# Deeper prefetch of the first-layer weight strips in the later super-blocks, with four extra strip slots in the shared SBUF arena

A Trainium2 kernel in Tile, reviewed for correctness before it was run.

## The reference

~~~python
import numpy as np
from scipy.special import erf
def setup_inputs():
    batch, m, k, h, n = 16, 512, 768, 3072, 768
    return {
        "x": np.random.randn(batch, m, k).astype(np.float32),
        "w1": np.random.randn(k, h).astype(np.float32),
        "b1": np.random.randn(h).astype(np.float32),
        "w2": np.random.randn(h, n).astype(np.float32),
    }
def reference(x: np.ndarray, w1: np.ndarray, b1: np.ndarray,
              w2: np.ndarray) -> np.ndarray:
    y = np.matmul(x, w1) + b1
    y = 0.5 * y * (1.0 + erf(y / np.sqrt(2.0)))
    return np.matmul(y, w2).astype(np.float32)
import numpy as _np_drawn
_drawn = setup_inputs
def setup_inputs():
    _np_drawn.random.seed(137043012)
    return _drawn()
~~~

## The kernel before

This version passed the check below.

Parts that the change does not touch are left out, as marked.

~~~python
from contextlib import ExitStack
import concourse.bass as bass
import concourse.tile as tile
from concourse import bass_utils, mybir
from concourse._compat import with_exitstack
from concourse.masks import make_identity
FP32 = mybir.dt.float32
F16 = mybir.dt.float16
P = 128
ADD = mybir.AluOpType.add
SUB = mybir.AluOpType.subtract
GELU = mybir.ActivationFunctionType.Gelu
PSUM = bass.MemoryType.PSUM
B11, B21, T1, B22, T3, T2, T4 = range(7)
RAW = {B11: (0, 0), T1: (0, 1), B21: (1, 0), B22: (1, 1)}
@with_exitstack
def kernel_body(
    ctx: ExitStack,
    tc: tile.TileContext,
    x: bass.AP,
    w1: bass.AP,
    b1: bass.AP,
    w2: bass.AP,
    out: bass.AP,
):
    nc = tc.nc
    B, M, K = x.shape
    H = w1.shape[1]
    N = w2.shape[1]
    R = B * M
    SB = 1024
    RH = SB // 2
    nsb = R // SB
    KQ = K // P // 2
    NH = H // P // 2
    N2 = N // 2
    NU = RH // P
    xr = x.rearrange("b (s p) k -> p (b s) k", p=P)
    orr = out.rearrange("b (s p) n -> p (b s) n", p=P)
    w1r = w1.rearrange("(kc p) c -> p kc c", p=P)
    w2r = w2.rearrange("(hc s p) n -> p s hc n", s=2, p=P)
    NQ = NH // 2
    N4 = N2 // 2
    FQ = 2 * N4
    wp = ctx.enter_context(tc.tile_pool(name="wp", bufs=1))
    pp = ctx.enter_context(tc.tile_pool(name="pp", bufs=1, space=PSUM))
    dp = ctx.enter_context(tc.tile_pool(name="dp", bufs=1, space=bass.MemoryType.DRAM))
    w1s = [dp.tile([P, 7 * KQ * P], F16, name=f"w1s{n}") for n in range(NH)]
    w2s = {(p, q): dp.tile([P, NQ, N4], F16, name=f"w2s{p}{q}")
           for p in range(1, 8) for q in range(1, 8)}
    ONE = 2
    WB = NQ * N4
    SBUFS = NH * RH
    LB = NQ * 2 * P
    RING = 10
    PAR = 2 * RH * N2 // P
    GR = 4 * NH * RH
    XT_N, XS_N = 4 * KQ * RH, 3 * KQ * RH
    WT_N = 7 * KQ * P
    W2_N = 2 * NH * N4
    GS_N = NH * P
    o_pw = 2 * GR
    o_wt = o_pw + 3 * 1024
    o_tmp = o_wt + 3 * WT_N
    o_x0 = o_tmp + 8 * RH
    o_x1 = o_x0 + W2_N + 2 * GS_N + W2_N
    o_w2 = o_x1 + XT_N + XS_N
    o_ring = o_wt + 2 * WT_N
    o_sum = o_ring + RING * WB
    o_lev = o_sum + 2 * SBUFS
    o_par = o_lev + 8 * LB
    assert XT_N + XS_N <= o_x1 - o_x0 and 2 * GS_N + PAR <= XT_N and W2_N <= XS_N
    assert 2 * XT_N + XS_N + 2 * WT_N + 3 * K <= GR
    arena = wp.tile([P, max(o_w2 + 4 * W2_N, o_par + 4 * PAR)], F16, name="arena")
    def cut(off, n, pattern=None, **dims):
        ap = arena[:, off:off + n]
        return ap.rearrange(pattern, **dims) if pattern else ap
    def halves(off):
        return [cut(off + h * (GR // 2), GR // 2, "p (c a r) -> p c a r", c=NH, a=2)
                for h in range(2)]
    Gs = [halves(0), halves(GR)]
    def g_of(sb):
        return Gs[min(sb, 1)]
    def xt_at(off):
        return cut(off, XT_N, "p (a c r) -> p a c r", a=2, c=2 * KQ)
    def xs_at(off):
        return [cut(off + k * (XS_N // 3), XS_N // 3, "p (c r) -> p c r", c=KQ)
                for k in range(3)]
    XTs = {0: xt_at(o_x0), 1: xt_at(o_x1)}
    XSs = {0: xs_at(o_x0 + XT_N), 1: xs_at(o_x1 + XT_N)}
    for sb in range(2, nsb):
        XTs[sb] = xt_at(sb % 2 * XT_N)
        XSs[sb] = xs_at(2 * XT_N)
    def wt_at(off):
        return cut(off, WT_N)
    def w1_raw(wt):
        return wt[:, 0:4 * KQ * P].rearrange("p (k c) -> p k c", c=2 * P)
    def w1_op(wt, slot):
        raw = wt[:, 0:4 * KQ * P].rearrange("p (a k b c) -> p a b k c", a=2, k=KQ, b=2)
        if slot in RAW:
            return raw[:, RAW[slot][0], RAW[slot][1]]
        return wt[:, slot * KQ * P:(slot + 1) * KQ * P].rearrange("p (k c) -> p k c", c=P)
    o_wt2 = 2 * XT_N + XS_N
    wt_own = [wt_at(o_wt + k * WT_N) for k in range(3)]
    W2P = 2 * W2_N
    o_far = [o_w2 + W2P, o_w2 + W2P + WT_N, o_w2 + W2P + 2 * WT_N, o_w2 + W2P - WT_N]
    slots = dict(enumerate([wt_at(o_wt + k * WT_N) for k in range(3)] + [wt_at(o) for o in o_far]))
    slots.update({7: slots[0], 8: slots[1], 9: slots[2], 10: slots[3], 11: slots[4]})
    wt_late = [wt_at(o_wt2), wt_at(o_wt2 + WT_N)] + wt_own[:2]
    xh_late = [cut(o_wt2 + 2 * WT_N + k * K, K) for k in range(3)]
    pws = [cut(o_pw + k * 1024, 1024).bitcast(FP32) for k in range(3)]
    ring = [cut(o_ring + k * WB, WB, "p (c n) -> p c n", c=NQ) for k in range(RING)]
    GA, GB = [cut(o_sum + k * SBUFS, SBUFS, "p (c r) -> p c r", c=NH) for k in range(2)]
    lev = [[cut(o_lev + (4 * b + k) * LB, LB, "p (c r) -> p c r", c=NQ) for k in range(4)]
           for b in range(2)]
    lev0 = [cut(o_par + PAR + k * LB, LB, "p (c r) -> p c r", c=NQ) for k in range(4)]
    par = [cut(o_par + k * PAR, PAR).bitcast(FP32).rearrange(
        "p (r t h n) -> p r t h n", r=2, t=2, h=2) for k in range(4)]
    def tmp_at(off):
        return cut(off, 4 * RH).bitcast(FP32).rearrange("p (a r) -> p a r", a=2)
    tmps = [tmp_at(o_par + 3 * k * PAR) for k in range(2)]
    tmps0 = [tmp_at(o_lev + 4 * k * RH) for k in range(2)]
    tmps1 = [tmp_at(o_tmp + 4 * k * RH) for k in range(2)]
    o_stage = o_wt + 2 * WT_N
    stage = [cut(o_stage + k * WB, WB, "p (c n) -> p c n", c=NQ)
             for k in range((o_x0 - o_stage) // WB)]
    w2rows = [cut(o_w2 + k * W2P, W2P, "p (c n) -> p c n", c=NH) for k in range(2)]
    w2v = {}
    for k, pair in enumerate(((B11, T3), (B21, B22))):
        for m, slot in enumerate(pair):
            w2v[slot] = w2rows[k][:, :, m * N2:(m + 1) * N2].rearrange("p c (h n) -> p h c n", h=2)
    for slot, off in ((T2, o_x0), (T1, o_x0 + W2_N + 2 * GS_N), (T4, o_x1 + XT_N)):
        w2v[slot] = cut(off, W2_N, "p (h c n) -> p h c n", h=2, c=NH)
    GS = [cut(o, GS_N, "p (c r) -> p c r", c=NH)
          for o in (o_x0 + W2_N, o_x0 + W2_N + GS_N, o_x1, o_x1 + GS_N)]
    osbs = [cut(o, PAR).bitcast(FP32).rearrange("p (a n) -> p a n", a=2)
            for o in (o_wt, o_x1 + 2 * GS_N)]
    par1, par4 = [cut(o, PAR).bitcast(FP32).rearrange("p (r t h n) -> p r t h n", r=2, t=2, h=2)
                  for o in (o_wt, o_x1 + 2 * GS_N)]
    par11 = cut(o_w2, W2P).bitcast(FP32).rearrange("p (c n) -> p c n", c=NH)[:, 0:8, 0:N4].rearrange(
        "p (r t h) n -> p r t h n", r=2, t=2)
    osbs1 = [cut(XT_N + k * PAR, PAR).bitcast(FP32).rearrange("p (a n) -> p a n", a=2)
             for k in range(2)]
    def lev_strip(c, r):
        return [Gs[0][k // 2][:, c:c + NQ, k % 2, r:r + 2 * P] for k in range(4)]
    b1t = wp.tile([P, 2 * NH], FP32, name="b1t")
    ident = wp.tile([P, P], F16, name="ident")
    bX = [pp.tile([P, 512], FP32, name=f"bX{k}") for k in range(2)]
    bY = [pp.tile([P, 512], FP32, name=f"bY{k}") for k in range(2)]
    bZ = pp.tile([P, 512], FP32, name="bZ")
    bW = pp.tile([P, 512], FP32, name="bW")
    bT = [pp.tile([P, 2 * KQ, P], F16, name=f"bT{k}") for k in range(2)]
    with tc.manual_schedule():
        soon, queue, late, slow = [], [], [], []
        def tt(o, a, b, op):
            nc.vector.tensor_tensor(out=o, in0=a, in1=b, op=op)
        def later(n, f, q=None):
            (queue if q is None else q).append((70 + n * 0.52, f))
        def sums(ns):
            for q in (soon, queue):
                while q and ns >= q[0][0] * 0.6:
                    ns -= q[0][0]
                    q.pop(0)[1]()
        def flush(q):
            while q:
                q.pop(0)[1]()
        wts = {}
        def hi_of(n):
            sb, k = divmod(n, NH)
            return k if sb < ONE else k // 2 + NQ * (k % 2)
        def load_wt(n):
            hi = hi_of(n)
            if n >= NH:
                wts[n] = wt_late[n % 4]
                nc.sync.dma_start(out=wts[n], in_=w1s[hi][:])
                return
            wts[n] = slots[n]
            nc.gpsimd.dma_start(out=w1_raw(wts[n]), in_=w1r[:, :, 2 * hi * P:2 * (hi + 1) * P])
        def keep(n):
            nc.sync.dma_start(out=w1s[hi_of(n)][:], in_=wts[n])
        def prep_wt(n):
            o = {s: w1_op(wts[n], s) for s in range(7)}
            for d, a, b in ((T3, B22, T1), (T1, T1, B11), (T2, B22, T1), (T4, B21, T2)):
                later(KQ * P, lambda d=d, a=a, b=b: tt(o[d], o[a], o[b], SUB), soon)
        def load_w2(k, c0, c1):
            nc.gpsimd.dma_start(out=w2rows[k][:, c0:c1, :], in_=w2r[:, k, c0:c1, :])
        W2C = 3
        def prep_w2(d, c, q):
            a, b = {T1: (T3, B11), T2: (B22, T1), T3: (B22, T3), T4: (B21, T2)}[d]
            o = [w2v[s][:, :, c:c + W2C, :] for s in (d, a, b)]
            later(2 * W2C * N4, lambda: tt(*o, SUB), q)
        SLOT = {1: B11, 2: B21, 3: B22, 4: T4, 5: T1, 6: T2, 7: T3}
        staged = [0]
        puts, raws = [], []
        def quarters(p):
            w = w2v[SLOT[p]]
            return w[:, 0, 0:NQ, :], w[:, 1, 0:NQ, :], w[:, 0, NQ:NH, :], w[:, 1, NQ:NH, :]
        def split_w2(p, t=None, q=None):
            b11, b12, b21, b22 = quarters(p)
            def put(q, src):
                nc.sync.dma_start(out=w2s[p, q][:], in_=src)
            if t is None:
                t = {n: stage[(staged[0] + k) % len(stage)] for k, n in enumerate((7, 5, 6, 4))}
                staged[0] += 4
            for n, a, b in ((7, b22, b12), (5, b12, b11), (6, b22, t[5]), (4, b21, t[6])):
                def f(n=n, a=a, b=b):
                    tt(t[n], a, b, SUB)
                    puts.append(lambda: put(n, t[n]))
                later(WB, f, slow if q is None else q)
            return t
        def raw_w2(p):
            b11, _, b21, b22 = quarters(p)
            for n, b in ((1, b11), (2, b21), (3, b22)):
                raws.append(lambda p=p, n=n, b=b: nc.sync.dma_start(out=w2s[p, n][:], in_=b))
        ORDER = (1, 6, 2, 7, 5, 4, 3)
        w2_order = [(ORDER[0], q) for q in (1, 2, 5, 6)]
        for i in range(1, 8):
            for d, q in ((0, 1), (1, 7), (0, 5), (1, 3), (0, 6), (1, 4), (0, 2)):
                if 0 <= i - d < 7:
                    w2_order.append((ORDER[i - d], q))
        w2_at = {pq: n for n, pq in enumerate(w2_order)}
        def ring_of(sb, n):
            return ring[((sb - ONE) * 49 + n) % RING]
        def load_ring(sb, n):
            if n < 49 and sb < nsb:
                nc.sync.dma_start(out=ring_of(sb, n), in_=w2s[w2_order[n]][:])
        xhs = {}
        def xh_of(sb, t):
            if sb < ONE:
                return cut(sb * GR + GR // 2 + t * K, K)
            return xh_late[t % 3]
        def load_x(sb, t):
            xhs[t] = xh_of(sb, t)
            nc.gpsimd.dma_start(out=xhs[t], in_=xr[:, sb * 8 + t, :])
        def xT_of(sb, t):
            return XTs[sb][:, t // NU, :, (t % NU) * P:(t % NU + 1) * P]
        def transpose_dma(sb, t):
            nc.sync.dma_start_transpose(out=xT_of(sb, t), in_=xhs[t])
        def copy_halves(out, in_):
            for c in (slice(0, KQ), slice(KQ, 2 * KQ)):
                nc.scalar.copy(out=out[:, c, :], in_=in_[:, c, :])
        def transpose_pe(sb, t, copy=nc.scalar.copy):
            for kc in range(2 * KQ):
                nc.tensor.transpose(out=bT[t % 2][:, kc, :], in_=xhs[t][:, kc * P:(kc + 1) * P],
                                    identity=ident[:])
            copy(out=xT_of(sb, t), in_=bT[t % 2][:])
        def blocks(sb):
            XT = XTs[sb]
            return [XT[:, a, c:c + KQ, :] for a in range(2) for c in (0, KQ)]
        def x_sums(sb, q, r=slice(0, RH), ks=range(4)):
            A11, A12, A21, A22 = [a[:, :, r] for a in blocks(sb)]
            S1, S2, S4 = [a[:, :, r] for a in XSs[sb]]
            n = KQ * len(range(RH)[r])
            ops = ((S1, A21, A22, ADD), (S2, S1, A11, SUB), (A21, A11, A21, SUB), (S4, A12, S2, SUB))
            for k in ks:
                later(n, lambda k=k: tt(*ops[k]), q)
        def g_sum(k, U, c0=0, c1=NH, q=None):
            G1, G2 = g_of(U // NU)
            r = slice(U % NU * P, (U % NU + 1) * P)
            g11, g21 = G1[:, c0:c1, 0, r], G1[:, c0:c1, 1, r]
            g12, g22 = G2[:, c0:c1, 0, r], G2[:, c0:c1, 1, r]
            s = [t[:, c0:c1, :] for t in GS]
            a, b, op = ((g21, g22, ADD), (s[0], g11, SUB), (g11, g21, SUB), (g12, s[1], SUB))[k]
            later((c1 - c0) * P, lambda: tt(s[k], a, b, op), q)
        G1, G2 = Gs[1]
        OPERAND = {1: G1[:, :, 0, :], 2: G2[:, :, 0, :], 3: GB, 4: G2[:, :, 1, :],
                   5: GA, 6: GB, 7: G1[:, :, 1, :]}
        def half_sums(c, ks=(0, 1, 2)):
            g11, g21, g22 = G1[:, c, 0, :], G1[:, c, 1, :], G2[:, c, 1, :]
            n = len(range(NH)[c]) * RH
            for k in ks:
                o, a, b, op = ((GA[:, c, :], g21, g22, ADD), (GB[:, c, :], GA[:, c, :], g11, SUB),
                               (g21, g11, g21, SUB))[k]
                later(n, lambda o=o, a=a, b=b, op=op: tt(o, a, b, op))
        def s4_sum(r, h):
            c, rr = slice(h * NQ, (h + 1) * NQ), slice(r * 2 * P, (r + 1) * 2 * P)
            later(NQ * 2 * P, lambda: tt(GB[:, c, rr], G2[:, c, 0, rr], GB[:, c, rr], SUB))
        def lev_of(i):
            return lev[(i - 1) % 2] if i else lev0
        def lev_sums(i, c0=0, c1=NQ, ks=(0, 1, 2, 3), q=None, p=None, levs=None):
            A = OPERAND[ORDER[i] if p is None else p]
            a11, a12 = A[:, c0:c1, 0:2 * P], A[:, NQ + c0:NQ + c1, 0:2 * P]
            a21, a22 = A[:, c0:c1, 2 * P:RH], A[:, NQ + c0:NQ + c1, 2 * P:RH]
            s = [t[:, c0:c1, :] for t in (lev_of(i) if levs is None else levs)]
            for k in ks:
                a, b, op = ((a21, a22, ADD), (s[0], a11, SUB), (a11, a21, SUB),
                            (a12, s[1], SUB))[k]
                later((c1 - c0) * 2 * P, lambda k=k, a=a, b=b, op=op: tt(s[k], a, b, op), q)
        class Unit1:
            F = RH
            C = KQ
            def __init__(self, g, sb, k):
                self.g, self.sb, self.k = g, sb, k
                self.hi = hi_of(sb * NH + k)
                self.wt = wts[k if sb < ONE else sb * NH + k]
                self.G = g_of(sb)
                self.XS = XSs[sb]
# ... lines 298 to 305 left out
            def alloc(self):
                self.tmp = (tmps1 if self.sb < ONE else
                            tmps0 if self.sb > ONE and self.k < 4 else tmps)[self.g % 2]
            def c12(self):
                return self.tmp[:, 0, :]
# ... lines 311 to 320 left out
        class Unit2:
            F = N2
            C = NH
            def __init__(self, g, sb, u):
                self.g, self.sb, self.u = g, sb, u
                self.lean = sb > 0
                self.o = (osbs1 if self.lean else osbs)[u % 2]
            def mm(self, p, dst, first, c0, c1):
                if self.lean and p in (1, 2, 4):
# ... lines 330 to 348 left out
            def right_done(self):
                c0 = N2 if self.lean else 0
                nc.sync.dma_start(out=orr[:, self.sb * 8 + self.u, c0:N], in_=self.o[:, 0, c0:N])
            def left_done(self, row, bank):
                if self.lean and row == 0:
                    return
                if self.lean:
                    tt(self.o[:, 1, 0:N2], bank[:, 0:N2], self.rows(par4), ADD)
                else:
                    nc.scalar.copy(out=self.o[:, row, 0:N2], in_=bank[:, 0:N2])
                if row == 1:
# ... lines 360 to 362 left out
        class Unit3:
            F = FQ
            C = 2 * NQ
            def __init__(self, g, sb, i):
# ... lines 367 to 369 left out
                add, dst = {1: (None, 0), 6: (0, 1), 2: (0, 0), 7: (1, 2), 5: (None, 3),
                            3: (1, 1), 4: (2, 0)}[self.p]
                self.add = None if add is None else par[add]
                self.dst = par[dst]
                self.alloc = lambda: None
            def mm(self, q, dst, first, c0, c1, ts=(0, 1)):
                A = OPERAND[self.p]
# ... lines 377 to 407 left out
            def store(self, r):
                bottom, right = {2: (0, 0), 3: (0, 1), 4: (1, 0), 5: (1, 1)}[self.p]
                s0 = self.sb * 8 + bottom * NU + 2 * r
                eng = nc.sync if self.sb + 1 == nsb and self.p != 2 else nc.gpsimd
                eng.dma_start(out=orr[:, s0:s0 + 2, right * N2:(right + 1) * N2],
                              in_=self.dst[:, r].rearrange("p t h n -> p t (h n)"))
# ... lines 414 to 420 left out
            def left_done(self, row, bank):
                o = self.quarter(self.dst, row, 0)
                if self.add is None:
                    nc.scalar.copy(out=o, in_=self.bank(bank))
                else:
                    nc.vector.tensor_tensor(out=o, in0=self.bank(bank),
                                            in1=self.quarter(self.add, row, 0), op=ADD)
                if row == 1:
                    self.finish()
            def finish(self):
                if not self.ends and self.p in (2, 3, 4):
                    self.store(0)
                    self.store(1)
# ... lines 434 to 440 left out
        class UnitH(Unit3):
            def __init__(self, g, sb, m):
# ... lines 443 to 445 left out
                self.w.update({1: b11, 2: b21, 3: b22})
                self.add = par1 if self.p == 2 else None
                self.dst = {1: par1, 4: par4, 2: par11}[self.p]
                self.alloc = lambda: None
# ... lines 450 to 468 left out
        HYBRID = (1, 4, 2)
# ... lines 470 to 480 left out
        def add_c22(u):
            w = u.pw[0]
            if isinstance(u, Unit3):
                nc.vector.tensor_tensor(out=u.c22(), in0=u.bank(bY[u.g % 2]), in1=u.bank(w), op=ADD)
            else:
                nc.vector.tensor_tensor(out=u.c22(), in0=bY[u.g % 2][:, 0:u.F],
                                        in1=w[:, 0:u.F], op=ADD)
# ... lines 488 to 493 left out
        def p5(u):
# ... lines 495 to 497 left out
            u.pw = [w, w]
            if isinstance(u, Unit3) and u.add is not None:
                u.pw[0] = pws[2]
                nc.vector.tensor_tensor(out=u.bank(u.pw[0]), in0=u.bank(bW),
                                        in1=u.quarter(u.add, 1, 1), op=ADD)
        def p3(u):
            u.mm(3, bZ, False, 0, u.C)
            w = u.pw[1]
            if isinstance(u, Unit3):
                nc.vector.tensor_tensor(out=u.c12(), in0=u.bank(bZ), in1=u.bank(w), op=ADD)
                if u.ends:
                    u.store(0)
            else:
                nc.vector.tensor_tensor(out=u.c12(), in0=bZ[:, 0:u.F], in1=w[:, 0:u.F], op=ADD)
        def p4(u):
# ... lines 513 to 517 left out
        def p6(u):
            u.mm(6, bY[u.g % 2], False, 0, u.C)
            on_act = isinstance(u, Unit3) or (isinstance(u, Unit2) and u.lean) or (isinstance(u, Unit1) and u.sb >= ONE and u.g % 2)
            if isinstance(u, Unit3) and u.add is not None:
                nc.vector.tensor_tensor(out=u.bank(bZ), in0=u.bank(bY[u.g % 2]),
                                        in1=u.quarter(u.add, 0, 1), op=ADD)
            elif on_act:
                nc.scalar.copy(out=bZ[:, 0:u.F], in_=bY[u.g % 2][:, 0:u.F])
            else:
                nc.vector.tensor_copy(out=bZ[:, 0:u.F], in_=bY[u.g % 2][:, 0:u.F])
        def p2(u):
# ... lines 529 to 531 left out
        def period(i, j, fill):
# ... lines 533 to 557 left out
            fill(1)
            if i and not lean:
                p5(i)
            fill(2)
# ... lines 562 to 580 left out
        for t in range(4):
            nc.sync.dma_start(out=xf[:, t, :], in_=xr[:, t, :])
        wts[0] = slots[0]
        for half in range(2):
            r = slice(half * KQ, (half + 1) * KQ)
# ... lines 586 to 592 left out
        nc.gpsimd.tensor_copy(out=xh_of(0, 4)[:, 0:1], in_=xf[:, 0, 0:1])
        load_wt(1)
        for t in range(4, 8):
            load_x(0, t)
        for n in range(2, 4):
            load_wt(n)
        def spin(n):
            for k in range(n):
# ... lines 601 to 603 left out
        for t in range(4):
            xhs[t] = xh_of(0, t)
            nc.vector.tensor_copy(out=xhs[t], in_=xf[:, t, :])
            transpose_pe(0, t, copy_halves if t == 3 else nc.scalar.copy)
            if t == 0:
                nc.tensor.transpose(out=bW[:, 0:2 * NH], in_=bf, identity=idf[0:2 * NH, 0:2 * NH])
                nc.scalar.copy(out=b1t[:], in_=bW[:, 0:2 * NH])
            spin(2)
        for r, c in ((slice(0, KQ), slice(0, P)), (slice(0, KQ), slice(P, 2 * P)),
                     (slice(KQ, 2 * KQ), slice(0, 2 * P))):
            nc.vector.tensor_copy(out=w1_raw(wts[0])[:, r, c], in_=wf[:, r, c])
        banks = {(0, 0): (bX[0], bY[0]), (1, 0): (bX[1], bY[1]),
                 (0, 1): (bW, bZ), (1, 1): (bX[1], bY[1])}
        def plain(n, row, side, half, r=slice(0, RH)):
            slot = ((B11, T1), (B21, B22))[half][side]
            for c in range(KQ):
                nc.tensor.matmul(out=banks[n, row][side][:, r], lhsT=w1_op(wts[n], slot)[:, c, :],
                                 rhs=blocks(0)[2 * row + half][:, c, r],
                                 start=half == 0 and c == 0 and r.start == 0,
# ... lines 623 to 645 left out
        plain(0, 1, 1, 1, top)
        for side in range(2):
            for half in range(2):
                plain(1, 1, side, half, top)
        x_sums(0, soon, top, (0, 1))
        x_sums(0, soon, bottom, (0, 1))
        flush(soon)
        for side in range(2):
            for half in range(2):
                plain(0, 1, side, half, bottom)
            plain_done(0, 1, side)
        plain(1, 1, 0, 0, bottom)
        plain(1, 1, 0, 1, bottom)
        plain_done(1, 1, 0)
        plain(1, 1, 1, 0, bottom)
        prep_wt(2)
        last = [soon.pop()]
        for k in (2, 3):
            for r in (top, bottom):
                x_sums(0, soon, r, (k,))
        flush(soon)
        soon += last
        seq = ([(0, k) for k in range(7)] +
               [(1, 0), (1, 1), (1, 2), (0, 7), (1, 3), (0, 8), (1, 4), (0, 9), (1, 6), (0, 10), (0, 11),
                (1, 5), (1, 10), (1, 11), (1, 7), (1, 8), (1, 9)])
        at = {u: n for n, u in enumerate(seq)}
        over = {7: 0, 8: 1, 9: 2, 10: 3, 11: 4}
        def load_next_x(sb, ts):
            for t in ts:
                load_x(sb, t)
        w2_at_pos = {8: (0, 0, 2), 9: (0, 2, 4), 11: (0, 4, 6), 13: (0, 6, 8),
                     at[1, 6] + 1: (0, 8, 10), at[1, 6] + 2: (0, 10, 12),
                     at[1, 5] + 1: (1, 7, 12), at[1, 10] + 1: (1, 0, 3), at[1, 11] + 1: (1, 3, 7)}
        def loads_a(pos):
            if pos == 0:
                load_wt(4)
                load_next_x(1, (0, 4, 1, 5))
                load_wt(5)
                load_next_x(1, (2, 6, 3, 7))
                load_wt(6)
            for n in range(7, NH):
                if pos == at[1, over[n]] + 1:
                    load_wt(n)
            if pos in w2_at_pos:
                load_w2(*w2_at_pos[pos])
        X1_PE = (3, 7)
        def transposes_a(pos):
            for t in (pos - 1, pos + 3):
                if t not in X1_PE:
                    transpose_dma(1, t)
        def fill_a(pos, slot):
            if pos == 2 and slot == 1:
                plain(1, 1, 1, 1, bottom)
                plain_done(1, 1, 1)
            if pos == at[1, 0] - 2 and slot in (2, 5):
                transpose_pe(1, X1_PE[slot // 3])
            if slot == (1 if pos < at[1, 0] else 4) and pos + 1 < len(seq) and seq[pos + 1][0] == 0:
                prep_wt(seq[pos + 1][1])
            if slot == 4:
                if pos in (3, 6):
                    prep_wt(pos // 6)
                for m, c in ((21, 9), (22, 0), (23, 3), (23, 6)):
                    if pos == m:
                        prep_w2(T2, c, queue)
                        prep_w2(T3, c, late if m == 23 else queue)
                if pos == 23:
                    for c in range(0, NH, W2C):
                        prep_w2(T4, c, late)
            if slot == 1:
                if pos in (at[1, 0] - 2, at[1, 0] - 1):
                    h = pos - at[1, 0] + 2
                    x_sums(1, soon, slice(h * RH // 2, (h + 1) * RH // 2))
                if pos == at[0, NH - 1] + 2:
                    for c in range(0, NH, W2C):
                        prep_w2(T1, c, queue)
                    for k in (0, 1):
                        g_sum(k, 0)
            if pos > at[0, NH - 1]:
                if slot in (1, 4):
                    sums((0, 1100, 0, 0, 1500)[slot])
            elif slot in (1, 2, 4, 5):
                sums((0, 600, 300, 0, 600, 300)[slot])
            if slot == 5:
                loads_a(pos)
                if pos < 5:
                    transposes_a(pos)
                for n in {at[1, 0]: (0, 2, 3, 4, 6, 5), at[1, 1]: (1,)}.get(
                        pos, seq[pos][1:] if pos > at[1, 6] and seq[pos][0] and seq[pos][1] > 6 else ()):
                    keep(n)
            if slot == 6:
                flush(soon)
        def fill_mm1(sb, k, slot):
            n = sb * NH + k
            if sb > ONE and k in (0, 1) and slot == 2:
                units3[5].c22_sum(k)
            if slot == 1:
                if k in (6, 10):
                    lev_sums(0, *((0, 3) if k == 6 else (3, 5)), q=soon)
                elif k >= 3 and k % 2 == 1:
                    m = (k - 3) // 2
                    half_sums(slice(m, m + NQ + 1, NQ), (0, 1, 2) if m < 4 else (0, 1))
                    if k == 9:
                        lev_sums(1, 0, 3)
                        lev_sums(2, 0, 3)
                sums(500)
            if slot == 4:
                sums(1500)
            if slot == 5:
                sums(500)
            if slot == 3 and sb + 1 < nsb:
                if 1 <= k < 9:
                    load_x(sb + 1, k - 1)
                if 3 <= k < 11:
                    transpose_dma(sb + 1, k - 3)
            if slot == 5:
                if k + 3 < NH and n + 3 not in wts:
                    load_wt(n + 3)
                if k >= 3:
                    for m in range(2 * (k - 3), min(2 * (k - 2), RING)):
                        load_ring(sb, m)
            if slot == 6:
                flush(soon)
        def drain(slot):
            while puts:
                puts.pop(0)()
            if slot > 1:
                for f in raws[:2]:
                    f()
                del raws[:2]
        def fill_mm2_one(sb, U, slot):
            if slot == 1:
                flush(queue)
                g_sum(2, U, q=soon)
                if U == 0:
                    g_sum(3, U, q=soon)
                flush(soon)
                if U == 0:
                    for p in (1, 2, 3, 5, 6, 7, 4):
                        raw_w2(p)
                    for p in (5, 6, 7, 3):
                        split_w2(p)
                    hyb_w[1] = split_w2(1)
            drain(slot)
            if slot == 2:
                soon.extend(late)
                late.clear()
                if U + 1 < NU:
                    g_sum(0, U + 1, q=soon)
            if slot == 3 and U > 0:
                g_sum(3, U, q=soon)
            if slot == 4 and U + 1 < NU:
                g_sum(1, U + 1, q=soon)
            if U + 1 == NU and slot == 2:
                lev_sums(None, p=HYBRID[0], levs=hyb_lev[0])
            if slot > 1:
                sums(1200)
            if slow and (U and slot > 1 or slot > 4):
                slow.pop(0)[1]()
                if slow and slot == 6:
                    slow.pop(0)[1]()
            if slot == 6 and U + 1 == NU:
                flush(slow)
                flush(queue)
        def fill_hyb(sb, m, slot):
            drain(slot)
            if m == 0 and slot == 1:
                o = (o_x0 + W2_N, o_x0 + W2_N + WB, o_wt + PAR, o_wt + PAR + WB)
                hyb_w[4] = split_w2(4, dict(zip((5, 6, 7, 4), map(wb_at, o))), queue)
                lev_sums(None, p=HYBRID[1], levs=hyb_lev[1])
            if m == 1 and slot == 1:
                lev_sums(None, p=HYBRID[2], levs=hyb_lev[2])
                o = (o_x1, o_x1 + WB)
                hyb_w[2] = split_w2(2, dict(zip((5, 6, 7, 4), [wb_at(k) for k in o] +
                                                [stage[staged[0] % len(stage)], hyb_w[1][7]])), queue)
            if m == 2 and slot == 2:
                for k in (0, 1):
                    g_sum(k, NU)
            if slot > 0:
                sums(1200)
            if slot == 6:
                flush(queue)
                if m == 2:
                    load_next_x(2, range(3))
        def fill_lean(sb, k, slot):
            U = NU + k
            drain(slot)
            if slot == 1:
                flush(queue)
                g_sum(2, U, q=soon)
                flush(soon)
            if slot == 2 and k + 1 < NU:
                g_sum(0, U + 1, q=soon)
            if slot == 3:
                g_sum(3, U, q=soon)
            if slot == 4 and k + 1 < NU:
                g_sum(1, U + 1, q=soon)
            if slot > 1:
                sums(1200)
            if k == 0 and slot == 6:
                for t in range(3):
                    transpose_dma(2, t)
                load_next_x(2, range(3, 6))
            if k == 1 and slot == 2:
                for n in range(2):
                    load_wt(2 * NH + n)
            if k == 1 and slot == 4:
                for t in range(3, 6):
                    transpose_dma(2, t)
                load_next_x(2, range(6, 8))
            if k == 2 and slot == 4:
                for t in range(6, 8):
                    transpose_dma(2, t)
            if k == 3 and slot == 4:
                x_sums(2, soon)
            if k == 3 and slot == 5:
                for n in (2, 3):
                    load_wt(2 * NH + n)
            if slot == 6 and k == NU - 1:
                flush(soon)
                flush(queue)
                drain(slot)
        def fill_mm2_two(sb, k, slot):
            if k == 0:
                if slot == 1:
                    lev_sums(0, NQ - 1, NQ, (0, 1), soon)
                    flush(soon)
                    lev_sums(0, NQ - 1, NQ, (2, 3), soon)
                    half_sums(slice(NQ - 1, NQ), (0, 1))
                    lev_sums(1, 3, NQ - 1)
                if slot == 6:
                    flush(queue)
                    half_sums(slice(NH - 1, NH), (0, 1))
# ... lines 878 to 902 left out
            if sb + 1 < nsb:
                if k in (0, 5, 6) and slot == 6:
                    load_wt((sb + 1) * NH + max(k - 4, 0))
                if k == 6 and slot == 1:
                    x_sums(sb + 1, queue)
# ... lines 908 to 915 left out
        for g, (kind, sb, k) in enumerate(units):
# ... lines 917 to 922 left out
            if g < len(seq):
                period(cur, prev, lambda slot: fill_a(g, slot))
            else:
                f = {Unit1: fill_mm1, Unit2: fill_lean if sb else fill_mm2_one, UnitH: fill_hyb,
                     Unit3: fill_mm2_two}[kind]
                period(cur, prev, lambda slot: f(sb, k, slot))
            prev = cur
        period(None, prev, lambda slot: None)
_INS = ['x', 'w1', 'b1', 'w2']
_OUTS = [((16, 512, 768), 'float32')]
def kernel(**inputs):
# ... lines 934 to 940 left out
    for name in _INS:
# ... lines 942 to 945 left out
        args.append(nc.dram_tensor(f"in_{name}_dram", a.shape, _mybir.dt.from_np(a.dtype), kind="ExternalInput").ap())
    for i, (shape, dtype) in enumerate(_OUTS):
        dt = _mybir.dt.from_np(_np.dtype(dtype))
        args.append(nc.dram_tensor(f"out_{i}_dram", shape, dt, kind="ExternalOutput").ap())
# ... lines 950 to 955 left out
~~~

## The change

From super-block 2 on, the seven prepared operands of each first-layer strip come back from the DRAM scratch `w1s`, and until now only four SBUF slots held them, so each strip was fetched three units ahead. The change adds four slots, `wt_far`, in the part of the arena that holds the second-level sums `lev`, which are only written late in the first-layer phase. Strips 4 to 7 go there and the others stay in `wt_late`. The loads can then be issued in the first five units, well ahead of use and before the ring loads and X transposes crowd the sync queue.

~~~diff
--- before.py
+++ after.py
@@ -106,8 +106,9 @@
     o_far = [o_w2 + W2P, o_w2 + W2P + WT_N, o_w2 + W2P + 2 * WT_N, o_w2 + W2P - WT_N]
     slots = dict(enumerate([wt_at(o_wt + k * WT_N) for k in range(3)] + [wt_at(o) for o in o_far]))
     slots.update({7: slots[0], 8: slots[1], 9: slots[2], 10: slots[3], 11: slots[4]})
     wt_late = [wt_at(o_wt2), wt_at(o_wt2 + WT_N)] + wt_own[:2]
+    wt_far = [wt_at(o_lev + k * WT_N) for k in range(4)]
     xh_late = [cut(o_wt2 + 2 * WT_N + k * K, K) for k in range(3)]
     pws = [cut(o_pw + k * 1024, 1024).bitcast(FP32) for k in range(3)]
     ring = [cut(o_ring + k * WB, WB, "p (c n) -> p c n", c=NQ) for k in range(RING)]
     GA, GB = [cut(o_sum + k * SBUFS, SBUFS, "p (c r) -> p c r", c=NH) for k in range(2)]
@@ -170,9 +171,10 @@
             return k if sb < ONE else k // 2 + NQ * (k % 2)
         def load_wt(n):
             hi = hi_of(n)
             if n >= NH:
-                wts[n] = wt_late[n % 4]
+                k = n % NH
+                wts[n] = wt_far[k - 4] if 4 <= k < 8 else wt_late[k % 4]
                 nc.sync.dma_start(out=wts[n], in_=w1s[hi][:])
                 return
             wts[n] = slots[n]
             nc.gpsimd.dma_start(out=w1_raw(wts[n]), in_=w1r[:, :, 2 * hi * P:2 * (hi + 1) * P])
@@ -757,10 +759,11 @@
                     load_x(sb + 1, k - 1)
                 if 3 <= k < 11:
                     transpose_dma(sb + 1, k - 3)
             if slot == 5:
-                if k + 3 < NH and n + 3 not in wts:
-                    load_wt(n + 3)
+                for m in {0: (3, 4), 1: (5, 6, 8), 2: (7, 9), 3: (10,), 4: (11,)}.get(k, ()):
+                    if sb * NH + m not in wts:
+                        load_wt(sb * NH + m)
                 if k >= 3:
                     for m in range(2 * (k - 3), min(2 * (k - 2), RING)):
                         load_ring(sb, m)
             if slot == 6:
~~~

## The check

The check is the build for the chip, then a run in the instruction-level simulator with its race detector on. The run must end, and the outputs must be finite and agree with the reference within bounds. The ways it can end:

A. it passes
B. a data race: two accesses to the same memory (SBUF, PSUM or DRAM) that nothing orders, a PSUM bank conflict among them
C. a semaphore race: a wait that different increments can meet, or an increment or clear that is not ordered with a wait and can change what the wait sees
D. deadlock or hang: instructions wait on each other for ever, whether the build finds the cycle, the simulator stops, or the run times out
E. NaN or inf turns up in an output or on the way
F. wrong values: finite, but they differ from the reference by more than the check allows
G. a read of memory that was never written or still holds another tile's data, or an access out of bounds
H. the build refuses the kernel: no space, an operand or instruction that the hardware rules do not allow, or a check of the builder such as low-precision accumulation
I. the chip stops the program with an error

## The review, before the run

All large buffers are slices of the single tile `arena`, and no semaphore is written by hand. Dependencies therefore follow program order over overlapping slices. The danger is not an unordered access but an ordered overwrite of data that is still needed.

**Offsets, in f16 elements.** `o_pw`=49152, `o_wt`=52224, `o_ring`=57600, `o_sum`=69120, `o_lev`=81408, `o_par`=93696, arena end 105984. WT_N=2688.
- `wt_far[0]` is 81408..84096 and `wt_far[1]` is 84096..86784.
- `wt_far[2]` is 86784..89472 and `wt_far[3]` is 89472..92160.
- All four end before `o_par`, so there is no out-of-bounds access and no extra space.

**Rotation of `wt_late`.** Strips 8, 9, 10 and 11 reuse slots 0 to 3 and load at slot 5 of units 1, 2, 3 and 4. Strip 8 replaces strip 0 one unit after unit 0. The old code had the same margin: `load_wt(n + 3)` in unit k refilled the slot of unit k-1. Safe.

**Load coverage.** The dictionary covers strips 3 to 11. Strips 0 to 2 come from `fill_mm2_two`, and strips 0 to 3 of super-block 2 from `fill_lean`. The `not in wts` guard avoids repeats. Every strip is loaded before its unit is built.

**`lev` sums against `wt_far`.** In the first-layer phase `lev_sums(1, 0, 3)` and `lev_sums(2, 0, 3)` are queued at k == 9, after unit 7 has used its strip. `lev0` lies at 96768 and up, outside the region. The last Unit3 reads `lev[1]` (87552 and up) during period 0. `wt_far[2]`, which reaches into it, loads only in period 1. Safe.

**Super-block 2, period 0.** `wt_far[0]` also overlaps `par4` (79744..82816), which the last lean Unit2 still uses as the previous unit, and `w2v[T4]` (82816..87424). The load is at slot 5; whether the `par4` read precedes it depends on lines left out of `period`. Doubtful, but not needed for the verdict.

**`tmps0` against `wt_far`: the least trustworthy place.** `tmps0 = [cut(o_lev + 4 * k * RH, ...)]` gives 81408..83456 and 83456..85504. `alloc` is unchanged: `tmps0 if self.sb > ONE and self.k < 4 else tmps`. So in super-blocks 3 to 7, units 0 to 3 keep their fp32 results in the region that now holds strips 4 and 5.
- Strip 4 loads at slot 5 of unit 0 into 81408..84096. Strip 5 loads at slot 5 of unit 1 into 84096..86784.
- Units 1 and 2 then run `nc.vector.tensor_tensor(out=u.c12(), ...)`, and `c12()` is `self.tmp[:, 0, :]`. One parity writes 81408..82432, the other 83456..84480. Both finish before unit 4 multiplies with strip 4.
- Nothing reloads the strip. Tile orders the DMA and the VectorE write, so the race detector sees an ordered overwrite.
- The load may also replace unit 0's own temporary before it is consumed.

Super-block 2 escapes this collision because `sb > ONE` is false there, with ONE = 2.

**What the damage looks like.** Strip 4 is read as f16, but its bytes are now fp32 sums of accumulated products. The low half-word of each is close to random mantissa bits. About 1 in 32 such half-words has an all-ones f16 exponent, which is NaN or inf. Roughly 512 fp32 values per partition on 128 partitions make thousands of them in the stationary operand. The matmuls, the Gelu output and the second layer then carry NaN into the output rows of super-block 3 onward.

**Deadlock and build.** Every new wait points to earlier program order, and the sync queue runs in that order. Shapes and dtypes of the strips are unchanged. No PSUM bank use changes.

A 3%, B 4%, C 1%, D 3%, E 74%, F 12%, G 1%, H 1%, I 1%.

Forecast: E

## The result

The version produced NaN or inf.

~~~text
NonfiniteError: the PE array's copy of I-3393's weights has 239 nan elements, 1.458740234375%
~~~

## The repair

A later version passed the same check. Against the failing version:

~~~diff
--- before.py
+++ after.py
@@ -101,19 +101,20 @@
             return raw[:, RAW[slot][0], RAW[slot][1]]
         return wt[:, slot * KQ * P:(slot + 1) * KQ * P].rearrange("p (k c) -> p k c", c=P)
     o_wt2 = 2 * XT_N + XS_N
     wt_own = [wt_at(o_wt + k * WT_N) for k in range(3)]
     W2P = 2 * W2_N
     o_far = [o_w2 + W2P, o_w2 + W2P + WT_N, o_w2 + W2P + 2 * WT_N, o_w2 + W2P - WT_N]
     slots = dict(enumerate([wt_at(o_wt + k * WT_N) for k in range(3)] + [wt_at(o) for o in o_far]))
     slots.update({7: slots[0], 8: slots[1], 9: slots[2], 10: slots[3], 11: slots[4]})
     wt_late = [wt_at(o_wt2), wt_at(o_wt2 + WT_N)] + wt_own[:2]
-    wt_far = [wt_at(o_lev + k * WT_N) for k in range(4)]
+    wt_far = [wt_at(o_lev + 8 * RH + k * WT_N) for k in range(3)]
+    assert 8 * RH + 3 * WT_N <= 8 * LB
     xh_late = [cut(o_wt2 + 2 * WT_N + k * K, K) for k in range(3)]
     pws = [cut(o_pw + k * 1024, 1024).bitcast(FP32) for k in range(3)]
     ring = [cut(o_ring + k * WB, WB, "p (c n) -> p c n", c=NQ) for k in range(RING)]
     GA, GB = [cut(o_sum + k * SBUFS, SBUFS, "p (c r) -> p c r", c=NH) for k in range(2)]
     lev = [[cut(o_lev + (4 * b + k) * LB, LB, "p (c r) -> p c r", c=NQ) for k in range(4)]
            for b in range(2)]
     lev0 = [cut(o_par + PAR + k * LB, LB, "p (c r) -> p c r", c=NQ) for k in range(4)]
     par = [cut(o_par + k * PAR, PAR).bitcast(FP32).rearrange(
         "p (r t h n) -> p r t h n", r=2, t=2, h=2) for k in range(4)]
@@ -166,20 +167,20 @@
             while q:
                 q.pop(0)[1]()
         wts = {}
         def hi_of(n):
             sb, k = divmod(n, NH)
             return k if sb < ONE else k // 2 + NQ * (k % 2)
         def load_wt(n):
             hi = hi_of(n)
             if n >= NH:
-                k = n % NH
-                wts[n] = wt_far[k - 4] if 4 <= k < 8 else wt_late[k % 4]
+                sb, k = divmod(n, NH)
+                wts[n] = wt_far[k - 4] if 4 <= k < 7 else wt_late[(sb + 2 + k - 7 * (k > 6)) % 4]
                 nc.sync.dma_start(out=wts[n], in_=w1s[hi][:])
                 return
             wts[n] = slots[n]
             nc.gpsimd.dma_start(out=w1_raw(wts[n]), in_=w1r[:, :, 2 * hi * P:2 * (hi + 1) * P])
         def keep(n):
             nc.sync.dma_start(out=w1s[hi_of(n)][:], in_=wts[n])
         def prep_wt(n):
             o = {s: w1_op(wts[n], s) for s in range(7)}
             for d, a, b in ((T3, B22, T1), (T1, T1, B11), (T2, B22, T1), (T4, B21, T2)):
@@ -754,19 +755,19 @@
                 sums(1500)
             if slot == 5:
                 sums(500)
             if slot == 3 and sb + 1 < nsb:
                 if 1 <= k < 9:
                     load_x(sb + 1, k - 1)
                 if 3 <= k < 11:
                     transpose_dma(sb + 1, k - 3)
             if slot == 5:
-                for m in {0: (3, 4), 1: (5, 6, 8), 2: (7, 9), 3: (10,), 4: (11,)}.get(k, ()):
+                for m in {0: (3, 4), 1: (5, 6, 7), 2: (8,), 3: (9,), 4: (10,), 8: (11,)}.get(k, ()):
                     if sb * NH + m not in wts:
                         load_wt(sb * NH + m)
                 if k >= 3:
                     for m in range(2 * (k - 3), min(2 * (k - 2), RING)):
                         load_ring(sb, m)
             if slot == 6:
                 flush(soon)
         def drain(slot):
             while puts:
~~~

## Which parts matter

Each of these was run through the same check:

- only the part of the repair at lines 110 to 110 (from `wt_far = [wt_at(o_lev + k * WT_N) for k in range(4)]`) of the failing version: was refused by the build ("IndexError: list index out of range /   line 575, in period: fill(5) /   line 932, in <lambda>: period(cur, prev, lambda slot: f(sb, k, slot))")
- only the part of the repair at lines 175 to 176 (from `k = n % NH`) of the failing version: produced NaN or inf, as before
- only the part of the repair at lines 763 to 763 (from `for m in {0: (3, 4), 1: (5, 6, 8), 2: (7, 9), 3: (10,), 4: (11,)}.get(`) of the failing version: produced NaN or inf, as before
- the repair without its part at lines 110 to 110 (from `wt_far = [wt_at(o_lev + k * WT_N) for k in range(4)]`) of the failing version: produced NaN or inf, as before
- the repair without its part at lines 175 to 176 (from `k = n % NH`) of the failing version: was refused by the build ("IndexError: list index out of range /   line 575, in period: fill(5) /   line 932, in <lambda>: period(cur, prev, lambda slot: f(sb, k, slot))")
- the repair without its part at lines 763 to 763 (from `for m in {0: (3, 4), 1: (5, 6, 8), 2: (7, 9), 3: (10,), 4: (11,)}.get(`) of the failing version: gave wrong values ("output 0 (16, 512, 768): relative error 8.666e-01 (under 2e-2 is asked for); farthest at (5, 454, 328): -6077.31640625 for 339.1386413574219")

## Why

The fault lies in the new line `wt_far = [wt_at(o_lev + k * WT_N) for k in range(4)]` together with an unchanged one, `tmps0 = [tmp_at(o_lev + 4 * k * RH) for k in range(2)]`: two temporaries in a region that also starts at `o_lev`. In f16 elements `o_lev` is 81408. `tmps0` covers 81408..83456 and 83456..85504. `wt_far[0]` is 81408..84096 and `wt_far[1]` is 84096..86784.

`alloc` picks `tmps0 if self.sb > ONE and self.k < 4`. With `ONE = 2`, units 0 to 3 of super-blocks 3 to 7 therefore keep fp32 results there.

The order within such a super-block is this.
- Strip 4 is loaded at slot 5 of unit 0, and strip 5 at slot 5 of unit 1.
- Units 1 and 2 have opposite `g % 2`, so one of them writes `tmps0[0]` after strip 4 has landed. Its `c12()` is `self.tmp[:, 0, :]`, 81408..82432.
- Nothing loads strip 4 again. Unit 4 then takes fp32 bytes as f16 weights. Strip 5 loses its front in the same way to `tmps0[1]`.

Each access is ordered after the previous one, so there is no race to report.

The message fits by number. A weight block has 128 × 128 = 16384 elements, and 239 of them is 1.458740234375%. If a block is wholly fp32, half its f16 elements are low half-words with nearly random bits. One in 32 of those 8192 has an all-ones exponent, about 256, nearly all NaN. High half-words of moderate fp32 values cannot have that exponent.

The curing line is the new base, `o_lev + 8 * RH`, which is 85504, exactly where `tmps0` ends. The repair without this line still produced NaN, and neither of the other two parts alone removed it. This is a cure: the regions no longer overlap.

The other parts follow from lost space. From 85504 only three slots fit below `o_par`: 8 * RH + 3 * WT_N = 12160 against 8 * LB = 12288, which the new assert states. Four would need 14848.
- The base line alone, or the repair without the `load_wt` part, was refused with `IndexError: list index out of range`, because strip 7 still asks for `wt_far[3]`.
- Strip 7 moves into `wt_late`. Nine strips per super-block now share its four slots, so the start shifts by one each super-block, hence `sb` in the index.
- Strips 7 and 11 then both map to slot (sb + 2) % 4. The failing schedule loads 11 at unit 4, before unit 7 reads strip 7. It also loads 8, 9 and 10 in units 1, 2 and 3, into the slots of those units' own strips 1, 2 and 3. The repair without the schedule part accordingly gave wrong values, relative error 8.666e-01; which of these reloads did it was not separated. The new table loads 11 at unit 8.

So the rotation and the schedule do not remove the NaN; they make the move to three slots correct. The assert guards the upper end only.

The evidence does not settle which strip, unit or super-block I-3393 belongs to, nor whether loading strip 4 also destroyed a temporary still in use. Read as fp32, f16 weights of ordinary size are finite; what would follow from them was not traced. The overlap of the old `wt_far[0]` with `par4` in super-block 2 was not tested apart from the rest; not run.

## On a chip

Yes: the temporary and the strip share SBUF bytes in an order that the program itself enforces, so a chip would also multiply with fp32 bytes read as f16, and the results from super-block 3 on would be wrong or NaN. This rests on the code's offsets and on the tool message; no chip run is shown.

## The review in hindsight

The forecast was right, and so was the cause. The deciding step was to compute the extent of `tmps0` beside `wt_far` and read `self.sb > ONE and self.k < 4` in `alloc`. It then turned the overlap into a letter by asking what fp32 low half-words look like as f16. Its estimate of 1 in 32 agrees with the 239 NaN elements in one weight block.

Two points were looser. "Both finish before unit 4 multiplies with strip 4" holds for units 1 and 2, but unit 3 also uses `tmps0`, and the review does not place its write. It also gave the damage for strip 4 only, though its own range 83456..84480 crosses 84096 and so reaches strip 5.

It left the overlap with `par4` and `w2v[T4]` open. The repaired version still loads strip 4 at slot 5 of unit 0 into 85504..88192, which overlaps `w2v[T4]` (82816..87424), and it passes. The bytes shared there, 85504..87424, are not the 82816..84096 that the old `wt_far[0]` shared with `w2v[T4]`, so the pass does not settle the old overlap; the `par4` part stays untested too.

## What to carry to other kernels

When a change places a new buffer in a hand-cut arena, list every other slice over the same bytes, including temporaries chosen by a condition, and compare their live spans over the first and the later outer trips. A region named after one use may serve another: here `o_lev` was also the base of `tmps0`, and only from super-block 3 on. Ordered overwrites inside one tile raise no race; here the values showed the fault, and fp32 bytes read as f16 can show up as NaN. When a slot is dropped to make room, recheck the rotation and the load schedule together: with the new rotation and the old schedule the run gave wrong values.
